# A change to a kernel

A Trainium2 kernel in Tile. Each change is traced through the code before it is run; then its result is given, and at the end why.

## The inputs

From the reference program:

~~~python
D_MODEL = 1024
BATCH = 1
SEQ = 256
DEPTH = 1
CHUNK = 64
Q_BLOCK = 2 * CHUNK
HEAD_DIM = 64
CONV_CH = 256
CONV_W = 3
SB_HEADS = 6
FOX_HEADS = 6
SB_DIM = SB_HEADS * HEAD_DIM
FOX_DIM = FOX_HEADS * HEAD_DIM
D_MIX = CONV_CH + SB_DIM + FOX_DIM
D_IN = 3 * CONV_CH + 3 * SB_DIM + 3 * FOX_DIM + FOX_HEADS
N_MOD = 6
N_EXPERTS = 32
TOP_K = 4
D_EXPERT = D_MODEL
SWIGLU_ALPHA = 1.702
SWIGLU_LIMIT = 7.0
EPS = 1e-6
kernel_name = 'hybrid_conv_stickbreak_fox_moe_adaln'
_drawn_inputs = setup_inputs
def setup_inputs(seed: int = 0) -> dict:
    key = jax.random.key(seed)
    ks = jax.random.split(key, 24)
    nrm = jax.random.normal
    f32 = jnp.float32
    L, D, E = DEPTH, D_MODEL, N_EXPERTS
    return {
        'x': nrm(ks[0], (BATCH, SEQ, D), f32),
        'c': nrm(ks[1], (BATCH, D), f32),
        'norm1_g': 1.0 + 0.05 * nrm(ks[2], (L, D), f32),
        'w_ada': 0.5 * D ** -0.5 * nrm(ks[3], (L, D, N_MOD * D), f32),
        'b_ada': 0.02 * nrm(ks[4], (L, N_MOD * D), f32),
        'w_in': D ** -0.5 * nrm(ks[5], (L, D, D_IN), f32),
        'conv_w': CONV_W ** -0.5 * nrm(ks[6], (L, CONV_W, CONV_CH), f32),
        'sb_q_g': 1.0 + 0.05 * nrm(ks[7], (L, HEAD_DIM), f32),
        'sb_k_g': 1.0 + 0.05 * nrm(ks[8], (L, HEAD_DIM), f32),
        'fox_q_g': 1.0 + 0.05 * nrm(ks[9], (L, HEAD_DIM), f32),
        'fox_k_g': 1.0 + 0.05 * nrm(ks[10], (L, HEAD_DIM), f32),
        'fox_f_b': 2.0 + 0.5 * nrm(ks[11], (L, FOX_HEADS), f32),
        'out_norm_g': 1.0 + 0.05 * nrm(ks[12], (L, D_MIX), f32),
        'w_out': D_MIX ** -0.5 * nrm(ks[13], (L, D_MIX, D), f32),
        'norm2_g': 1.0 + 0.05 * nrm(ks[14], (L, D), f32),
        'router_w': D ** -0.5 * nrm(ks[15], (L, D, E), f32),
        'router_b': 0.01 * nrm(ks[16], (L, E), f32),
        'w_mlp1': D ** -0.5 * nrm(ks[17], (L, E, D, 2 * D_EXPERT), f32),
        'b_mlp1': 0.01 * nrm(ks[18], (L, E, 2 * D_EXPERT), f32),
        'w_mlp2': D_EXPERT ** -0.5 * nrm(ks[19], (L, E, D_EXPERT, D), f32),
        'b_mlp2': 0.01 * nrm(ks[20], (L, E, D), f32),
    }
def setup_inputs(seed=0):
    import zlib
    import numpy as np
    out = dict(_drawn_inputs(seed))
    spreads = {}
    factors = {'sb_q_g': 5.896,
     'sb_k_g': 6.644,
     'fox_q_g': 6.262,
     'fox_k_g': 5.046,
     'router_b': 3.484,
     'b_mlp1': 28.214,
     'b_mlp2': 34.867}
    for name, (base, spread) in spreads.items():
        noise = np.random.default_rng([zlib.crc32(name.encode()), seed]).standard_normal(out[name].shape)
        drawn = base * np.exp(spread * noise) if base else spread * noise
        out[name] = __import__('jax').numpy.asarray(drawn.astype(out[name].dtype))
    for name, factor in factors.items():
        out[name] = (out[name] * factor).astype(out[name].dtype)
    return out
~~~

## The kernel

This version passes the check below.

~~~python
from contextlib import ExitStack, nullcontext
import concourse.bass as bass
import concourse.tile as tile
from concourse import mybir
from concourse.masks import make_identity
from concourse._compat import with_exitstack
F32 = mybir.dt.float32
F32R = mybir.dt.float32r
BF16 = mybir.dt.bfloat16
I32 = mybir.dt.int32
U32 = mybir.dt.uint32
AF = mybir.ActivationFunctionType
ALU = mybir.AluOpType
AX = mybir.AxisListType
PSUM = bass.MemoryType.PSUM
P = 128
D = 1024
KD = D // P
S = 256
NT = S // P
NE = 32
TOPK = 4
HD = 64
EPS = 1e-6
BIG = -1.0e30
CH = 2048
KINDS = {"l": 5, "h": 8, "x": 2, "c": 3}
RING = "xcclhhhhhhcxhhllll"
CAP = 64
MORE = ((64, 32), (96, 64), (160, 64), (224, 32))
C_C, C_N1, C_N2, C_ON, C_CW, C_G = 0, 8, 16, 24, 32, 38
C_FB, C_RB, C_BC = 42, 48, 80
NP1 = 128
NB = 3 * D
def bcast(ap, n):
    return ap.rearrange("p (a o) -> p a o", o=1).to_broadcast([ap.shape[0], ap.shape[1], n])
@with_exitstack
def trunk(ctx: ExitStack, tc: tile.TileContext, x_d, p1_d, p2_d, be_d, ada_d, win_d, wout_d, w1_d, w2_d, out_d):
    nc = tc.nc
    const = ctx.enter_context(tc.tile_pool(name="const", bufs=1))
    ring = ctx.enter_context(tc.tile_pool(name="ring", bufs=2))
    tmp = ctx.enter_context(tc.tile_pool(name="tmp", bufs=2))
    sm = ctx.enter_context(tc.tile_pool(name="sm", bufs=2))
    psA = ctx.enter_context(tc.tile_pool(name="psA", bufs=2, space=PSUM))
    psB = ctx.enter_context(tc.tile_pool(name="psB", bufs=2, space=PSUM))
    def big(kind, name):
        return ring.tile([P, CH], F32, tag=kind, bufs=KINDS[kind], name=name)
    def t4(name):
        return tmp.tile([P, 1536], F32, tag="t4", bufs=1, name=name)
    def t2k(name, dtype=F32):
        return tmp.tile([P, 512], dtype, tag="t2", name=name)
    def t4o(name):
        return tmp.tile([P, 1024], F32, tag="o", name=name)
    def t1k(name):
        return sm.tile([P, 256], F32, tag="aT", bufs=4, name=name)
    def pa(name):
        return psA.tile([P, 2, 512], F32, tag="A", name=name)
    def pj(name):
        return psB.tile([P, 512], F32, tag="J", name=name)
    def pb(name):
        return psB.tile([P, 512], F32, tag="B", name=name)
    last = []
    def mm(out, lhsT, rhs, start, stop):
        last[:] = [nc.tensor.matmul(out, lhsT, rhs, start=start, stop=stop, skip_group_check=True).ins]
    def turn(out, in_):
        last[:] = [nc.tensor.transpose(out, in_, ident).ins]
    def queue(*stages):
        for stage in stages:
            with tc.issue_after(last[0]) if last else nullcontext():
                stage()
    def mm3(out, lhsT, rhs, start, stop):
        for i, j in ((0, 0), (0, 1), (1, 0)):
            mm(out, lhsT[i].bitcast(F32R), rhs[j].bitcast(F32R), start and i + j == 0, stop and i == 1)
    def load(src, name, p=P):
        t = big("l", name)[0:p, 0:src.shape[1]]
        nc.sync.dma_start(t, src)
        return t
    def split(t, name):
        hi, lo = big("h", f"{name}h"), big("h", f"{name}l")
        for i in range(2):
            cs = slice(i * CH // 2, (i + 1) * CH // 2)
            nc.scalar.copy(hi[:, cs].bitcast(F32R), t[:, cs])
            nc.vector.tensor_tensor(lo[:, cs].bitcast(F32R), t[:, cs], hi[:, cs], op=ALU.subtract)
        return hi, lo
    def view(pair, pattern, **kw):
        return tuple(t.rearrange(pattern, **kw) for t in pair)
    nc.scalar.preload_act_table_set("natural_log_exp_and_others")
    p1 = const.tile([P, NP1], F32, name="p1")
    nc.scalar.dma_start(p1, p1_d)
    xr = const.tile([P, NT, D], F32, name="xr")
    nc.sync.dma_start(xr, x_d.rearrange("(t p) d -> p t d", p=P))
    fw, ba, rw = (t1k(n) for n in ("fw", "ba", "rw"))
    ident = const.tile([P, P], F32, name="ident")
    make_identity(nc, ident)
    ident3 = const.tile([3 * NE, NE], BF16, name="ident3")
    for i in range(3):
        r = slice(i * NE, (i + 1) * NE)
        nc.vector.tensor_copy(ident3[r, :], ident[r, r])
    one = const.tile([P, 1], F32, name="one")
    nc.vector.memset(one, 1.0)
    masks = big("c", "masks").rearrange("p (n c) -> p n c", c=P)
    nones, LT, NGE, zero, BD = (masks[:, i, :] for i in range(5))
    ONGT = masks[:, 5:7, :]
    NSB = masks[:, 7:10, :]
    NFX = masks[:, 10:13, :]
    ones = ONGT[:, 0, :]
    nc.vector.memset(ones, 1.0)
    nc.vector.memset(nones, -1.0)
    nc.vector.memset(zero, 0.0)
    def keep(out, src, fill, sign, op):
        nc.gpsimd.affine_select(out=out, in_=src, compare_op=op, fill=fill, base=0,
                                pattern=[[-sign, P]], channel_multiplier=sign)
    LE = const.tile([P, P], F32, name="LE")
    keep(LE, ones, 0.0, -1, ALU.is_ge)
    keep(LT, ones, 0.0, -1, ALU.is_gt)
    keep(NGE, nones, 0.0, 1, ALU.is_ge)
    keep(ONGT[:, 1, :], ones, 0.0, 1, ALU.is_gt)
    GT = ONGT[:, 1, :]
    for t, sign, op in ((NSB, -1, ALU.is_gt), (NFX, 1, ALU.is_ge)):
        nc.vector.memset(t[:, 1, :], 0.0)
        for b in (0, 2):
            keep(t[:, b, :], zero, BIG, sign, op)
    nc.vector.memset(BD, 0.0)
    nc.vector.memset(BD[0:64, 0:64], 1.0)
    nc.vector.memset(BD[64:128, 64:128], 1.0)
    SEL = const.tile([P, 1], F32, name="SEL")
    nc.vector.memset(SEL, 0.0)
    for j in range(4):
        nc.vector.memset(SEL[32 * j:32 * j + 1, :], 1.0)
    SELE = const.tile([P, NE], F32, name="SELE")
    for j in range(4):
        r = slice(32 * j, 32 * j + 32)
        nc.vector.tensor_copy(SELE[r, :], ident[r, r])
    SEL6 = SELE[:, 0:6]
    slots = const.tile([P, CAP + 32], F32, name="slots")
    iote = const.tile([P, NE], F32, name="iote")
    for t, base in ((slots, 1), (iote, 0)):
        n = t.shape[1]
        ints = t2k(f"iota{base}", I32)[:, 0:n]
        nc.gpsimd.iota(ints, pattern=[[1, n]], base=base, channel_multiplier=0)
        nc.vector.tensor_copy(t, ints)
    epsc = const.tile([P, 1], F32, name="epsc")
    nc.vector.memset(epsc, EPS)
    def rsqrt_mean(out, in_, n):
        nc.scalar.activation(out, in_, AF.Ln, scale=1.0 / n, bias=epsc)
        nc.scalar.activation(out, out, AF.Exp, scale=-0.5)
    hT2 = tuple(big("c", f"hT{i}").rearrange("p (k s) -> p k s", k=KD) for i in "hl")
    ada, win, wout, raw = {}, {}, {}, {}
    order = "a0 a4 w0 a1 a5 w6 a2 a6 a3 a7 p0 w1 w7 p1 p2 w2 w3 a8 a12 w4 a9 a16 w5 a10 a13 w8 a11 a17 b0 w9 a14 a18 w10 b1 a20 a15 w11 a19 a21 a22 a23 o0 o1 o2 o3"
    for name in order.split():
        kind, c = name[0], int(name[1:])
        if kind == "p":
            nc.sync.dma_start((fw, ba, rw)[c], p2_d[c])
        elif kind == "b":
            raw[c] = load(be_d[:, 2 * D * c:min(NB, 2 * D * c + 2 * D)], name, 3 * NE)
        else:
            tiles, src = {"a": (ada, ada_d), "w": (win, win_d), "o": (wout, wout_d)}[kind]
            tiles[c] = load(src[c], name)
    parts = {}
    silu = const.tile([P, KD], F32, name="silu")
    nc.scalar.activation(silu, p1[:, C_C:C_C + KD], AF.Exp, scale=-1.0)
    nc.vector.tensor_scalar(silu, silu, 1.0, None, op0=ALU.add)
    nc.vector.reciprocal(silu, silu)
    nc.vector.tensor_mul(silu, silu, p1[:, C_C:C_C + KD])
    def ada_pe(c, ps):
        w = ada[c].rearrange("p (k n) -> p k n", k=KD)
        for h in range(2):
            for j in range(4):
                k = 2 * j + h
                mm(ps[32 * j:32 * j + 32, :], silu[:, k:k + 1].to_broadcast([P, 32]), w[:, k, :], h == 0, h == 1)
    def ada_dve(c):
        w = ada[c].rearrange("p (k n) -> p k n", k=KD)
        part = sm.tile([P, 256], F32, tag="partp", bufs=3, name=f"part{c}")
        nc.vector.tensor_scalar(part, w[:, 0], silu[:, 0:1], None, op0=ALU.mult)
        for k in range(1, KD):
            nc.vector.scalar_tensor_tensor(part, w[:, k], silu[:, k:k + 1], part, op0=ALU.mult, op1=ALU.add)
        return part
    def ada_cols(m, c, cols, gain, ps, parts, add):
        for i, part in enumerate(parts):
            for j in range(2):
                mm(ps[:, 2 * i + j:2 * i + j + 1], part[:, j * P:(j + 1) * P], add, True, True)
        cs = slice(2 * c, 2 * c + 2)
        bias = p1[:, C_BC + 8 * m:C_BC + 8 * m + 16].rearrange("p (m k) -> p m k", m=2)
        nc.vector.tensor_tensor(cols[:, :, cs], ps.rearrange("p (m k) -> p m k", m=2), bias[:, :, cs], op=ALU.add)
        nc.vector.scalar_tensor_tensor(cols[:, 1, cs], cols[:, 1, cs], 1.0, p1[:, gain + 2 * c:gain + 2 * c + 2],
                                       op0=ALU.add, op1=ALU.mult)
    xn = big("x", "xn").rearrange("p (t d) -> p t d", t=NT)
    hT = big("x", "hT").rearrange("p (k s) -> p k s", k=KD)
    for t in range(NT):
        ss = sm.tile([P, 1], F32, tag="ss", name=f"n1ss{t}")
        nc.scalar.activation(t4(f"n1j{t}")[:, 0:D], xr[:, t, :], AF.Square, accum_out=ss)
        rsqrt_mean(ss, ss, D)
        nc.vector.tensor_scalar(xn[:, t, :], xr[:, t, :], ss, None, op0=ALU.mult)
    ts1 = const.tile([P, 2, KD], F32, name="ts1")
    t1, s1 = ts1[:, 0, :], ts1[:, 1, :]
    turned1 = {}
    def turn1(c):
        turned1[c] = pb(f"hTps{c}").rearrange("p (k s) -> p k s", k=2)
        for i in range(2):
            for t in range(NT):
                k = 2 * c + i
                turn(turned1[c][:, i, t * P:(t + 1) * P], xn[:, t, k * P:(k + 1) * P])
    def ada1(c):
        parts[c] = pa(f"adaps{c}"), t2k(f"part{c}").rearrange("p (m n) -> p m n", m=2)
        ps, part = parts[c]
        for m in range(2):
            ada_pe(4 * m + c, ps[:, m, 0:256])
        nc.scalar.copy(part, ps[:, :, 0:256])
    def modulated1(c):
        ps, part = parts.pop(c)
        ada_cols(0, c, ts1, C_N1, ps[:, 0, 256:260], (part[:, 0, :], part[:, 1, :]), SEL)
        for i in range(2):
            k = 2 * c + i
            tr = turned1[c][:, i, :]
            nc.vector.tensor_scalar(hT[:, k, :], tr, s1[:, k:k + 1], t1[:, k:k + 1], op0=ALU.mult, op1=ALU.add)
            nc.scalar.copy(hT2[0][:, k, :].bitcast(F32R), hT[:, k, :])
            nc.vector.tensor_tensor(hT2[1][:, k, :].bitcast(F32R), hT[:, k, :], hT2[0][:, k, :], op=ALU.subtract)
    gains = const.tile([P, 4], F32, name="gains")
    nc.vector.tensor_copy(gains, p1[:, C_G:C_G + 4])
    for j in (0, 2):
        nc.vector.tensor_scalar(gains[:, j:j + 1], p1[:, C_G + j:C_G + j + 1], HD ** -0.5, None, op0=ALU.mult)
    class Proj:
        def __init__(self, c, ps=None):
            self.c, self.ps = c, pj(f"pr{c}") if ps is None else ps
            self.w = view(split(win[c], f"win{c}"), "p (k n) -> p k n", k=KD)
            self.k = 0
        def steps(self, n=KD):
            a, b = (hT2, self.w) if 6 <= self.c <= 8 else (self.w, hT2)
            for k in range(self.k, self.k + n):
                for j in range(2):
                    mm3(self.ps[:, j * S:(j + 1) * S], [x[:, k, j * P:(j + 1) * P] for x in a], [x[:, k, :] for x in b],
                        k == 0 and j == 0, k == KD - 1)
            self.k += n
            return self.ps
    def proj(c):
        return Proj(c).steps()
    def v_cols(ps, c):
        at = (c - 6) * S
        nc.scalar.copy(v[:, :, at:at + S], ps.rearrange("p (t n) -> p t n", t=NT))
    def qk_norm(ps, i):
        sq = t2k(f"qksq{i}")
        nc.scalar.activation(sq, ps, AF.Square)
        ps2 = pb(f"qkss{i}")
        mm(ps2, BD, sq, True, True)
        rsqrt_mean(sq, ps2, HD)
        mixer, pair = i // 3, i % 3
        for j in range(2):
            nc.vector.scalar_tensor_tensor(qk[mixer][:, 2 * pair + j, :], ps[:, j * S:(j + 1) * S],
                                           gains[:, 2 * mixer + j:2 * mixer + j + 1],
                                           sq[:, j * S:(j + 1) * S], op0=ALU.mult, op1=ALU.mult)
    def two(t):
        return t[:, 0:768].rearrange("p (h s) -> p h s", h=2), t[:, 1024:1792].rearrange("p (h s) -> p h s", h=2)
    def sb_scores(pair):
        q, k = qk[0][:, 2 * pair, :], qk[0][:, 2 * pair + 1, :]
        ps = pa(f"sb{pair}")
        for blk in range(2):
            for j in range(2):
                r = slice(64 * j, 64 * j + 64)
                if blk == 0:
                    mm(ps[:, j, 0:256], k[r, 0:P], q[r, :], True, False)
                else:
                    mm(ps[:, j, 256:384], k[r, P:S], q[r, P:S], False, True)
        z = ps[:, :, 0:384]
        e, r = two(big("h", f"sbt{pair}"))
        nc.scalar.activation(e, z, AF.Abs)
        nc.scalar.activation(e, e, AF.Exp, scale=-1.0)
        nc.scalar.activation(e, e, AF.Ln, bias=1.0)
        nc.vector.scalar_tensor_tensor(r, z, 0.0, e, op0=ALU.max, op1=ALU.add)
        for b in (0, 2):
            blk_ = r[:, :, b * P:(b + 1) * P]
            nc.vector.tensor_mul(blk_, blk_, LT.rearrange("p (o s) -> p o s", o=1).to_broadcast([P, 2, P]))
        return ps, e, r
    def sb_weights(ps, e, r):
        for j in range(2):
            mm(ps[:, j, 0:384], NGE, r[:, j, :], False, False)
            mm(ps[:, j, P:S], nones, r[:, j, 256:384], False, True)
        for j in range(2):
            nc.vector.tensor_tensor(e[:, j, :], ps[:, j, 0:384], NSB.rearrange("p b s -> p (b s)"), op=ALU.add)
        nc.scalar.activation(e, e, AF.Exp)
        return e
    def values(w, chunk):
        ps = pb(f"pv{chunk}")
        head = 2 * (chunk - 2)
        for t in range(NT):
            for j in range(2):
                o = ps[64 * j:64 * j + 64, 0:256] if t == 0 else ps[64 * j:64 * j + 64, P:S]
                rhs = w[:, j, 0:256] if t == 0 else w[:, j, 256:384]
                mm(o, v[:, t, (head + j) * HD:(head + j + 1) * HD], rhs, t == 0, t == 1)
        sq = t4o(f"hn{chunk}")
        nc.scalar.copy(sq[:, 512:512 + S], ps[:, 0:S])
        nc.scalar.activation(sq[:, 0:S], sq[:, 512:512 + S], AF.Square)
        return sq
    def head_norm(sq, chunk):
        ps = pb(f"hnps{chunk}")
        mm(ps[:, 0:S], BD, sq[:, 0:S], True, True)
        rsqrt_mean(sq[:, 256:256 + S], ps[:, 0:S], HD)
        nc.vector.scalar_tensor_tensor(yT[:, chunk, :], sq[:, 512:512 + S], p1[:, C_ON + chunk:C_ON + chunk + 1],
                                       sq[:, 256:256 + S], op0=ALU.mult, op1=ALU.mult)
    logf = const.tile([P, NT, 6], F32, name="logf")
    def forget_gate():
        ps = pb("flog")
        for h in range(2):
            for j in range(4):
                k = 2 * j + h
                mm(ps[32 * j:32 * j + 32, :S], fw[:, 32 * k:32 * k + 32], hT[:, k, :], h == 0, h == 1)
        part = sm.tile([P, 256], F32, tag="part", name="flogp")
        nc.scalar.copy(part, ps[:, :S])
        ps = pb("flogt")
        for t in range(NT):
            mm(ps[:, 8 * t:8 * t + 6], part[:, t * P:(t + 1) * P], SEL6, True, True)
        f = sm.tile([P, NT, 6], F32, tag="f", name="f")
        g = sm.tile([P, NT, 6], F32, tag="f", name="g")
        nc.vector.tensor_tensor(f, ps[:, 0:16].rearrange("p (t n) -> p t n", t=NT)[:, :, 0:6],
                                p1[:, C_FB:C_FB + 6].rearrange("p (o n) -> p o n", o=1).to_broadcast([P, NT, 6]),
                                op=ALU.add)
        nc.scalar.activation(g, f, AF.Abs)
        nc.scalar.activation(g, g, AF.Exp, scale=-1.0)
        nc.scalar.activation(g, g, AF.Ln, bias=1.0)
        nc.vector.scalar_tensor_tensor(logf, f, 0.0, g, op0=ALU.min, op1=ALU.subtract)
    def fox_scores(pair):
        q, k = qk[1][:, 2 * pair, :], qk[1][:, 2 * pair + 1, :]
        tt = big("h", f"fxt{pair}")
        fa = tt[:, 0:512].rearrange("p (j t s) -> p j t s", j=2, t=2)
        w = tt[:, 1024:1792].rearrange("p (h s) -> p h s", h=2)
        for j in range(2):
            for t in range(NT):
                nc.vector.tensor_scalar(fa[:, j, t, :], LE, logf[:, t, 2 * pair + j:2 * pair + j + 1], None, op0=ALU.mult)
        ps = pa(f"fx{pair}")
        for blk in range(2):
            for j in range(2):
                r = slice(64 * j, 64 * j + 64)
                if blk == 0:
                    mm(ps[:, j, 0:P], q[r, 0:P], k[r, 0:P], True, False)
                else:
                    mm(ps[:, j, P:384], q[r, P:S], k[r, :], False, False)
        for j in range(2):
            h = 2 * pair + j
            mm(ps[:, j, 0:P], fa[:, j, 0, :], GT, False, False)
            mm(ps[:, j, P:S], logf[:, 0, h:h + 1].to_broadcast([P, P]), GT, False, False)
            mm(ps[:, j, P:384], fa[:, j, 1, :], ONGT.rearrange("p b s -> p (b s)"), False, True)
        st = sm.tile([P, 2, 3, 2], F32, tag="st", name=f"st{pair}")
        for j in range(2):
            nc.vector.tensor_tensor(w[:, j, :], ps[:, j, 0:384], NFX.rearrange("p b s -> p (b s)"), op=ALU.add)
            for b, cols in ((0, slice(0, P)), (1, slice(P, 384))):
                nc.vector.tensor_reduce(st[:, j, 0, b:b + 1], w[:, j, cols], axis=AX.X, op=ALU.max)
            nc.vector.tensor_scalar(st[:, j, 0, :], st[:, j, 0, :], -1.0, None, op0=ALU.mult)
            for b, cols in ((0, slice(0, P)), (1, slice(P, 384))):
                nc.scalar.activation(w[:, j, cols], w[:, j, cols], AF.Exp, bias=st[:, j, 0, b:b + 1],
                                     accum_out=st[:, j, 1, b:b + 1])
            nc.vector.reciprocal(st[:, j, 2, :], st[:, j, 1, :])
            for b, cols in ((0, slice(0, P)), (1, slice(P, 384))):
                nc.vector.tensor_scalar(w[:, j, cols], w[:, j, cols], st[:, j, 2, b:b + 1], None, op0=ALU.mult)
        return tt, w
    def fox_weights(tt, w, pair):
        ps = pa(f"fxT{pair}")
        wT = tt[:, 0:768].rearrange("p (h s) -> p h s", h=2)
        for j in range(2):
            for b in range(3):
                turn(ps[:, j, b * P:(b + 1) * P], w[:, j, b * P:(b + 1) * P])
        nc.scalar.copy(wT, ps[:, :, 0:384])
        return wT
    def conv_taps(ps, b):
        tt = t4o(f"cvt{b}")
        nc.scalar.copy(tt[:, 0:S], ps[:, 0:S])
        vp = tt[:, 256:256 + S + 2]
        nc.vector.memset(vp[:, 0:2], 0.0)
        nc.vector.tensor_mul(vp[:, 2:], tt[:, 0:S], ps[:, S:2 * S])
        cw = p1[:, C_CW + 3 * b:C_CW + 3 * b + 3]
        y = sm.tile([P, S], F32, tag="part", name=f"cy{b}")
        nc.vector.tensor_scalar(y, vp[:, 0:S], cw[:, 0:1], None, op0=ALU.mult)
        nc.vector.scalar_tensor_tensor(y, vp[:, 1:S + 1], cw[:, 1:2], y, op0=ALU.mult, op1=ALU.add)
        nc.vector.scalar_tensor_tensor(y, vp[:, 2:S + 2], cw[:, 2:3], y, op0=ALU.mult, op1=ALU.add)
        return y
    def conv_out(ps, y, b):
        sq = t4o(f"hn{b}")
        nc.vector.tensor_mul(sq[:, 512:512 + S], y, ps[:, b * S:(b + 1) * S])
        nc.scalar.activation(sq[:, 0:S], sq[:, 512:512 + S], AF.Square)
        return sq
    g1 = sm.tile([P, D], F32, tag="xg", bufs=1, name="g1")
    g2 = const.tile([P, 512], F32, name="g2")
    g2q = const.tile([P, 256], F32, name="g2q")
    ts2 = const.tile([P, 2, KD], F32, name="ts2")
    t2, s2 = ts2[:, 0, :], ts2[:, 1, :]
    def rows(m, c):
        ps = pb(f"adaps{m}{c}")[:, 0:256]
        ada_pe(4 * m + c, ps)
        if m == 5 and c == 0:
            parts[m] = t4("part5")
        parts[m, c] = parts[m][:, 256 * c:256 * c + 256] if m == 5 else sm.tile([P, 256], F32, tag="part", name=f"part{m}{c}")
        nc.scalar.copy(parts[m, c], ps)
    def gate_row(m, c):
        ps = pb(f"row{m}{c}")[:, 0:256]
        row = c if m == 2 else 4 + c
        mm(ps, SEL.to_broadcast([P, P]), parts.pop((m, c)), True, False)
        mm(ps, ident[:, row:row + 1].to_broadcast([P, P]), ba, False, True)
        if m == 2:
            nc.scalar.copy(g1[:, 256 * c:256 * c + 256], ps)
        else:
            r = slice(0, 64) if c < 2 else slice(64, 128)
            nc.scalar.copy(g2[r, 256 * (c % 2):256 * (c % 2) + 256], ps[r, :])
            nc.scalar.copy(g2q[32 * c:32 * c + 32, :], ps[32 * c:32 * c + 32, :])
    def cols2(m, c):
        parts[m, c] = ada_dve(4 * m + c)
    def mod2(c):
        ada_cols(3, c, ts2, C_N2, pb(f"ac2{c}")[:, 0:4], [parts.pop((m, c)) for m in (3, 4)], one)
    ops = {}
    def out_proj(t, ks, first=False, last=False, ns=(0, 1)):
        if t not in ops:
            ops[t] = pa(f"op{t}")
        ps = ops[t]
        for i, k in enumerate(ks):
            for n in ns:
                mm(ps[:, n, :], yT[:, k, t * P:(t + 1) * P], wout[k // 2][:, k % 2 * D + n * 512:k % 2 * D + (n + 1) * 512],
                   first and i == 0, last and i == len(ks) - 1)
    be = const.tile([3 * NE, NB], BF16, name="be")
    def biases(i):
        r = raw[i]
        cs = slice(2 * D * i, 2 * D * i + r.shape[1])
        nc.scalar.copy(be[:, cs], r)
        for p in (2 * NE, NE):
            nc.vector.tensor_tensor(r[0:p], r[0:p], be[0:p, cs], op=ALU.subtract)
            nc.scalar.copy(be[0:p, cs], r[0:p])
    two_ps = pa("pr17")
    early = {}
    def begin(c, ps=None):
        early[c] = Proj(c, ps)
    def steps(c, n=KD):
        early[c].steps(n - early[c].k)
    queue(lambda: turn1(0),
          lambda: ada1(0),
          lambda: begin(0),
          lambda: turn1(1),
          lambda: modulated1(0),
          lambda: ada1(1),
          lambda: modulated1(1),
          lambda: begin(6),
          lambda: steps(0, 4),
          lambda: turn1(2),
          lambda: ada1(2),
          lambda: turn1(3),
          lambda: steps(6, 4),
          lambda: modulated1(2),
          lambda: ada1(3),
          lambda: steps(0, 6),
          lambda: modulated1(3),
          lambda: steps(6, 6),
          lambda: begin(1, two_ps[:, 0, :]),
          lambda: steps(1, 6),
          lambda: steps(0),
          lambda: steps(6),
          lambda: steps(1),
          lambda: begin(7, two_ps[:, 1, :]),
          lambda: steps(7))
    qk = [big(k, n).rearrange("p (i s) -> p i s", s=S) for k, n in (("x", "qkSB"), ("h", "qkFX"))]
    v = big("x", "v").rearrange("p (t n) -> p t n", t=NT)
    yT = big("h", "yT").rearrange("p (k s) -> p k s", k=KD)
    for t in (qk[1], yT):
        nc.vector.tensor_copy(t[:, 0, 0:1], one)
    forget_gate()
    qk_norm(early[0].ps, 0)
    v_cols(early[6].ps, 6)
    qk_norm(early[1].ps, 1)
    v_cols(early[7].ps, 7)
    a2 = proj(2)
    s0 = sb_scores(0)
    rows(2, 0)
    cols2(3, 0)
    a3 = proj(3)
    s1_ = sb_scores(1)
    qk_norm(a2, 2)
    gate_row(2, 0)
    rows(2, 1)
    w0 = sb_weights(*s0)
    cols2(4, 0)
    a4 = proj(4)
    qk_norm(a3, 3)
    d0 = values(w0, 2)
    gate_row(2, 1)
    rows(2, 2)
    mod2(0)
    w1 = sb_weights(*s1_)
    s2_ = sb_scores(2)
    cols2(3, 1)
    a5 = proj(5)
    head_norm(d0, 2)
    qk_norm(a4, 4)
    d1 = values(w1, 3)
    f0 = fox_scores(0)
    gate_row(2, 2)
    rows(2, 3)
    w2 = sb_weights(*s2_)
    cols2(4, 1)
    a8 = proj(8)
    head_norm(d1, 3)
    qk_norm(a5, 5)
    v_cols(a8, 8)
    d2 = values(w2, 4)
    gate_row(2, 3)
    mod2(1)
    f1 = fox_scores(1)
    x0 = fox_weights(*f0, 0)
    cols2(3, 2)
    a9 = proj(9)
    head_norm(d2, 4)
    d3 = values(x0, 5)
    y0 = conv_taps(a9, 0)
    f2 = fox_scores(2)
    x1 = fox_weights(*f1, 1)
    cols2(4, 2)
    biases(0)
    rows(5, 0)
    a10 = proj(10)
    head_norm(d3, 5)
    d4 = values(x1, 6)
    y1 = conv_taps(a10, 1)
    mod2(2)
    rows(5, 1)
    x2 = fox_weights(*f2, 2)
    cols2(3, 3)
    biases(1)
    a11 = proj(11)
    head_norm(d4, 6)
    d5 = values(x2, 7)
    rows(5, 2)
    d6 = conv_out(a11, y0, 0)
    cols2(4, 3)
    out_proj(0, (2, 3), first=True)
    head_norm(d5, 7)
    head_norm(d6, 0)
    rows(5, 3)
    d7 = conv_out(a11, y1, 1)
    out_proj(0, (4, 5))
    head_norm(d7, 1)
    mod2(3)
    out_proj(0, (6, 7, 0, 1), last=True)
    xn2 = const.tile([P, NT, D], F32, name="xn2")
    lg = const.tile([P, NT, NE], F32, name="lg")
    top = const.tile([P, NT, 8], F32, name="top")
    idx = const.tile([P, NT, 8], U32, name="idx")
    idf = const.tile([P, NT, 8], F32, name="idf")
    tw = const.tile([P, NT, 8], F32, name="tw")
    rs = const.tile([P, NT, 3], F32, name="rs")
    mask = const.tile([P, NT, NE], F32, name="mask")
    gate = const.tile([P, NT, NE], F32, name="gate")
    ss2 = const.tile([P, NT, 2], F32, name="ss2")
    def residual(t, n):
        cs = slice(512 * n, 512 * n + 512)
        y = t2k(f"n2j{t}{n}")
        nc.vector.tensor_mul(y, ops[t][:, n, :], g1[:, cs])
        nc.vector.tensor_add(xr[:, t, cs], xr[:, t, cs], y)
        nc.scalar.activation(y, xr[:, t, cs], AF.Square, accum_out=ss2[:, t, n:n + 1])
    rstd2 = const.tile([P, NT], F32, name="rstd2")
    def norm2(t):
        r = rstd2[:, t:t + 1]
        nc.vector.tensor_add(r, ss2[:, t, 0:1], ss2[:, t, 1:2])
        rsqrt_mean(r, r, D)
        nc.scalar.activation(xn2[:, t, 0:512], xr[:, t, 0:512], AF.Copy, scale=r)
        nc.vector.tensor_scalar(xn2[:, t, 512:D], xr[:, t, 512:D], r, None, op0=ALU.mult)
    h2T = {}
    def turned2(t):
        h2T[t] = t4o(f"h2T{t}").rearrange("p (k s) -> p k s", k=KD)
        for b in range(2):
            ps = pb(f"h2ps{t}{b}")
            for i in range(4):
                k = 4 * b + i
                turn(ps[:, i * P:(i + 1) * P], xr[:, t, k * P:(k + 1) * P])
            o = h2T[t][:, 4 * b:4 * b + 4, :]
            ps = ps.rearrange("p (k s) -> p k s", k=4)
            if b:
                nc.vector.tensor_copy(o, ps)
            else:
                nc.scalar.copy(o, ps)
    def route(t):
        ps = pb(f"lg{t}")
        for h in range(2):
            for j in range(4):
                k = 4 * h + j
                mm(ps[32 * j:32 * j + 32, 0:P], rw[:, NE * k:NE * (k + 1)], h2T[t][:, k, :], h == 0, h == 1)
        part = sm.tile([P, 256], F32, tag="part", name=f"lgp{t}")
        nc.scalar.copy(part[:, 0:P], ps[:, 0:P])
        ps = pb(f"lgt{t}")
        mm(ps[:, 0:NE], part[:, 0:P], SELE, True, True)
        nc.vector.scalar_tensor_tensor(lg[:, t, :], ps[:, 0:NE], rstd2[:, t:t + 1], rc, op0=ALU.mult, op1=ALU.add)
        nc.vector.max(top[:, t, :], lg[:, t, :])
        nc.vector.max_index(idx[:, t, :], top[:, t, :], lg[:, t, :])
        nc.vector.tensor_copy(idf[:, t, :], idx[:, t, :])
        for i in range(TOPK):
            which = idf[:, t, i:i + 1]
            if i == 0:
                nc.vector.tensor_scalar(mask[:, t, :], iote, which, None, op0=ALU.is_equal)
            else:
                nc.vector.scalar_tensor_tensor(mask[:, t, :], iote, which, mask[:, t, :], op0=ALU.is_equal, op1=ALU.add)
    def gates(t):
        nc.vector.tensor_scalar(rs[:, t, 0:1], top[:, t, 0:1], -1.0, None, op0=ALU.mult)
        nc.scalar.activation(tw[:, t, 0:TOPK], top[:, t, 0:TOPK], AF.Exp, bias=rs[:, t, 0:1],
                             accum_out=rs[:, t, 1:2])
        nc.vector.reciprocal(rs[:, t, 2:3], rs[:, t, 1:2])
        nc.vector.tensor_scalar(tw[:, t, 0:TOPK], tw[:, t, 0:TOPK], rs[:, t, 2:3], None, op0=ALU.mult)
        for i in range(TOPK):
            which = idf[:, t, i:i + 1]
            w = tw[:, t, i:i + 1]
            if i == 0:
                nc.vector.tensor_scalar(gate[:, t, :], iote, which, w, op0=ALU.is_equal, op1=ALU.mult)
            else:
                gi = sm.tile([P, NE], F32, tag="gi", name=f"gi{t}{i}")
                nc.vector.tensor_scalar(gi, iote, which, w, op0=ALU.is_equal, op1=ALU.mult)
                nc.vector.tensor_add(gate[:, t, :], gate[:, t, :], gi)
    rc = const.tile([P, NE], F32, name="rc")
    ps = pb("rc")
    for k in range(KD):
        mm(ps[:, 0:NE], t2[:, k:k + 1].to_broadcast([P, P]), rw[:, NE * k:NE * (k + 1)], k == 0, k == KD - 1)
    nc.vector.tensor_tensor(rc, ps[:, 0:NE], p1[:, C_RB:C_RB + NE], op=ALU.add)
    rwk = rw.rearrange("p (k n) -> p k n", k=KD)
    nc.vector.tensor_tensor(rwk, rwk, bcast(s2, NE), op=ALU.mult)
    for n in range(2):
        residual(0, n)
    pos = const.tile([P, NT, NE], F32, name="pos")
    def place(t):
        ps = pb(f"pos{t}")[:, 0:NE]
        if t:
            mm(ps, one.to_broadcast([P, P]), mask[:, 0, :], True, False)
        mm(ps, LE, mask[:, t, :], t == 0, True)
        nc.vector.tensor_tensor(pos[:, t, :], ps, mask[:, t, :], op=ALU.mult)
    def onehot(oh, base, m, es, pos):
        at = slots[:, base:base + m].rearrange("p (o c) -> p o c", o=1).to_broadcast([P, len(es), m])
        nc.vector.tensor_tensor(oh, at, bcast(pos[:, es[0]:es[0] + len(es)], m), op=ALU.is_equal)
    def gather(ps, oh, t, w):
        for k in range(KD):
            mm(ps[:, k * w:(k + 1) * w], xn2[:, t, k * P:(k + 1) * P], oh.rearrange("p e c -> p (e c)"),
               t == 0 and k * w % 512 == 0, t == NT - 1)
    def modulated2(xg, ps, w):
        for k in range(KD):
            o = xg[:, k].rearrange("p e c -> p (e c)")
            if k % 2:
                nc.vector.tensor_scalar(o, ps[:, k * w:(k + 1) * w], s2[:, k:k + 1], t2[:, k:k + 1],
                                        op0=ALU.mult, op1=ALU.add)
            else:
                nc.scalar.activation(o, ps[:, k * w:(k + 1) * w], AF.Identity, scale=s2[:, k:k + 1], bias=t2[:, k:k + 1])
    def slots_first(sc, og, name):
        ps = pb(f"og{name}")
        for t in range(NT):
            turn(ps[:, t * P:(t + 1) * P], og[:, t].rearrange("p e c -> p (e c)"))
        nc.scalar.copy(sc, ps[:, 0:S])
    ready = {}
    class Prepare:
        def __init__(self, e):
            self.e = e
            self.oh = sm.tile([P, NT, 2, CAP], F32, tag="part", name=f"oh{e}")
            self.ps = pa(f"xg{e}").rearrange("p b m -> p (b m)")
        def half(self, t):
            onehot(self.oh[:, t], 0, CAP, [self.e, self.e + 1], pos[:, t])
            gather(self.ps, self.oh[:, t], t, 2 * CAP)
        def rest(self):
            e = self.e
            xg = sm.tile([P, KD, 2, CAP], F32, tag="xg", bufs=1, name=f"xg{e}")
            modulated2(xg, self.ps, 2 * CAP)
            og = sm.tile([P, NT, 2, CAP], F32, tag="partp", bufs=3, name=f"og{e}")
            ox = sm.tile([P, NT, 2, 32], F32, tag="ox", name=f"ox{e}")
            sc = sm.tile([P, S], F32, tag="sc", name=f"sc{e}")
            for t in range(NT):
                if e == 0:
                    gates(t)
                onehot(ox[:, t], CAP, 32, [e, e + 1], pos[:, t])
                nc.vector.tensor_tensor(og[:, t], self.oh[:, t], bcast(gate[:, t, e:e + 2], CAP), op=ALU.mult)
            slots_first(sc, og, e)
            for i in range(2):
                ready[e + i] = xg[:, :, i, :], sc, ox[:, :, i, :]
    def prepare(e):
        p = Prepare(e)
        for t in range(NT):
            p.half(t)
        p.rest()
    out_proj(1, range(KD), True, True, (0,))
    turned2(0)
    norm2(0)
    residual(1, 0)
    out_proj(1, range(0, 4), True, False, (1,))
    route(0)
    out_proj(1, range(4, KD), False, True, (1,))
    residual(1, 1)
    place(0)
    p0 = Prepare(0)
    turned2(1)
    p0.half(0)
    norm2(1)
    route(1)
    for c in range(4):
        gate_row(5, c)
    place(1)
    p0.half(1)
    ps = pb("cnt")
    for t in range(NT):
        mm(ps[0:1, 0:NE], one, mask[:, t, :], t == 0, t == NT - 1)
    cnt = const.tile([1, NE], I32, name="cnt")
    p0.rest()
    nc.vector.tensor_copy(cnt, ps[0:1, 0:NE])
    w1s, w2s = {}, {}
    todo = [(e, i) for e in range(NE) for i in range(12)]
    def prefetch(n):
        for _ in range(min(n, len(todo))):
            e, i = todo.pop(0)
            t = big(RING[(12 * e + i) % len(RING)], f"we{e}_{i}")
            nc.sync.dma_start(t, w1_d[e, i] if i < 8 else w2_d[e, i - 8])
            (w1s if i < 8 else w2s).setdefault(e, []).append(t)
    prefetch(len(RING))
    def inner(x, m):
        c = P // m // 2
        return x.rearrange("p (h s c n) -> p h c s n", h=2, s=2, c=c), c
    def first(u, e, G, xg, m, name, a=None):
        n = 512 * m // P
        jobs = [(ident3[:, e:e + 1].to_broadcast([3 * NE, m]), be[:, G * D:(G + 1) * D])]
        for k in range(KD):
            jobs.append((xg[:, k], w1s[e][4 * G + k // 2][:, k % 2 * D:(k % 2 + 1) * D]))
        for i, (lhsT, w) in enumerate(jobs):
            w, c = inner(w, m)
            for q in range(P // m):
                mm(u[m * q:m * q + m, 0:2 * n].rearrange("p (s n) -> p s n", s=2), lhsT, w[:, q // c, q % c],
                   i == 0, i == KD)
        t = t2k(f"sw{name}")
        gl, sg = t[:, 0:n], t[:, n:2 * n]
        if a is None:
            a = sm.tile([P, 256], F32, tag="partp", bufs=3, name=f"a{name}")
        ln = a[:, 0:n]
        nc.vector.tensor_scalar(gl, u[:, 0:n], 7.0, None, op0=ALU.min)
        nc.scalar.activation(sg, gl, AF.Sigmoid, scale=1.702)
        nc.vector.tensor_scalar(ln, u[:, n:2 * n], 7.0, -7.0, op0=ALU.min, op1=ALU.max)
        nc.vector.scalar_tensor_tensor(ln, ln, 1.0, gl, op0=ALU.add, op1=ALU.mult)
        nc.vector.tensor_mul(ln, ln, sg)
        return ln
    def turned(ln, m, aT, name):
        n = 512 * m // P
        ps = pb(f"aT{name}")
        for j in range(n // P):
            turn(ps[:, j * P:(j + 1) * P], ln[:, j * P:(j + 1) * P])
        nc.scalar.copy(aT.rearrange("p j s -> p (j s)"), ps[:, 0:n])
    def second(ps, e, G, aT, m):
        n = D * m // P
        jobs = [] if G else [(ident3[:, e:e + 1].to_broadcast([3 * NE, m]), be[:, 2 * D:3 * D])]
        k = 4 * G
        for q in range(P // m):
            for j in range(n // 2 // P):
                jobs.append((aT[:, j, m * q:m * q + m], w2s[e][k // 2][:, k % 2 * D:(k % 2 + 1) * D]))
                k += 1
        for i, (lhsT, w) in enumerate(jobs):
            for q in range(P // m):
                mm(ps[m * q:m * q + m, 0:n], lhsT, w[:, q * n:(q + 1) * n], G == 0 and i == 0, G == 1 and i == len(jobs) - 1)
    def scatter(o, sc, name):
        for t in range(NT):
            y = pa(f"y{name}_{t}")
            for h in range(2):
                mm(y[:, h, :], sc[:, t * P:(t + 1) * P], o[:, h * 512:h * 512 + 512], True, True)
            nc.vector.tensor_add(xr[:, t, :], xr[:, t, :], y.rearrange("p h m -> p (h m)"))
    def gather32(xg, oh, name):
        ps = pb(f"xg{name}")[:, 0:256]
        for t in range(NT):
            x = xn2[:, t, :].rearrange("p (k q i) -> p q k i", k=KD, q=4)
            for q in range(4):
                mm(ps[32 * q:32 * q + 32, :].rearrange("p (k i) -> p k i", k=KD), oh[:, t], x[:, q], t == 0, t == 1)
        nc.vector.transpose(xg.rearrange("p k c -> p (k c)"), ps)
        nc.vector.tensor_tensor(xg, xg, bcast(s2, 32), op=ALU.mult)
        nc.vector.tensor_tensor(xg, xg, bcast(t2, 32), op=ALU.add)
    def more(e, base, m):
        name = f"{e}_{base}"
        n, c = D * m // P, P // m
        ov = t4(f"ov{name}")
        a, sc = ov[:, 0:256], ov[:, 256:512]
        xg = ov[:, 512:512 + KD * m].rearrange("p (k c) -> p k c", k=KD)
        aT = ov[:, 1024:1024 + KD * m].rearrange("p (g j s) -> p g j s", g=2, s=P)
        og = ov[:, 1024:1280].rearrange("p (t e c) -> p t e c", t=NT, e=c)
        if base == CAP:
            oh = ready[e][2]
        else:
            oh = ov[:, 0:NT * m].rearrange("p (t e c) -> p t e c", t=NT, e=1)
            past = sm.tile([P, NT, 1], F32, tag="past", bufs=1, name=f"past{name}")
            nc.vector.tensor_scalar(past, pos[:, :, e:e + 1], float(base), None, op0=ALU.subtract)
            for t in range(NT):
                onehot(oh[:, t], 0, m, [0], past[:, t])
            oh = oh[:, :, 0, :]
        if m == 32:
            gather32(xg, oh, name)
        else:
            ps = pa(f"xg{name}").rearrange("p b m -> p (b m)")
            for t in range(NT):
                gather(ps, oh[:, t].rearrange("p (e c) -> p e c", e=1), t, m)
            modulated2(xg.rearrange("p k (e c) -> p k e c", e=1), ps, m)
        for t in range(NT):
            nc.vector.tensor_scalar(og[:, t], oh[:, t:t + 1, :].to_broadcast([P, c, m]), gate[:, t, e:e + 1], None, op0=ALU.mult)
        slots_first(sc, og, name)
        us = pa(f"u{name}")
        for G in range(2):
            turned(first(us[:, G, :], e, G, xg, m, f"{name}_{G}", a), m, aT[:, G], f"{name}_{G}")
        ps = pa(f"o{name}")[:, 0, :]
        for G in range(2):
            second(ps, e, G, aT[:, G], m)
        o = ov[:, 512:512 + n]
        nc.vector.tensor_mul(o, ps[:, 0:n], g2 if c == 2 else g2q)
        for t in range(NT):
            for i in range(c // 2):
                y = pa(f"y{name}_{t}{i}")
                for h in range(2):
                    r = slice(m * (2 * i + h), m * (2 * i + h) + m)
                    mm(y[:, h, 0:n], sc[r, t * P:(t + 1) * P], o[r, :], True, True)
                x = xr[:, t, 2 * i * n:2 * (i + 1) * n].rearrange("p (h n) -> p h n", h=2)
                nc.vector.tensor_add(x, x, y[:, :, 0:n])
    def if_more(n_e, e, blocks=MORE):
        with tc.If(n_e > blocks[0][0]):
            more(e, *blocks[0])
            if blocks[1:]:
                if_more(n_e, e, blocks[1:])
    late = None
    for e in range(NE):
        if e:
            prefetch(4)
        xg, sc, _ = ready[e]
        aT = [sm.tile([P, 2, P], F32, tag="aT", bufs=4, name=f"aT{e}_{G}") for G in range(2)]
        with tc.issue_after(last[0]) if e else nullcontext():
            a = first(pj(f"u{e}_0"), e, 0, xg, CAP, f"{e}_0")
        if late:
            scatter(*late)
        turned(a, CAP, aT[0], f"{e}_0")
        a = first(pj(f"u{e}_1"), e, 1, xg, CAP, f"{e}_1")
        if e % 2 and e + 1 < NE:
            prepare(e + 1)
        ps = pj(f"o{e}")
        if e:
            second(ps, e, 0, aT[0], CAP)
        n_e = nc.values_load(cnt[0:1, e:e + 1], min_val=0, max_val=S)
        if_more(n_e, e)
        if e == 0:
            second(ps, e, 0, aT[0], CAP)
        prefetch(8)
        turned(a, CAP, aT[1], f"{e}_1")
        second(ps, e, 1, aT[1], CAP)
        if e % 2 == 0:
            o = t4o(f"o{e}")
        for h in range(2):
            r = slice(64 * h, 64 * h + 64)
            nc.vector.tensor_mul(o[64 * (e % 2):64 * (e % 2) + 64, 512 * h:512 * h + 512], ps[r, :], g2[r, :])
        late = (o, sc, str(e)) if e % 2 else None
        del w1s[e], w2s[e]
    scatter(*late)
    nc.sync.dma_start(out_d.rearrange("(t p) d -> p t d", p=P), xr)
def _layout(inp):
    import numpy as np
    f = {k: np.asarray(v) for k, v in inp.items()}
    def cols(v, n=P):
        return v.reshape(-1, n).T
    def rows(v, n):
        return np.broadcast_to(v.reshape(1, -1), (P, n))
    def pad(v):
        return np.concatenate([v, np.zeros((P - v.shape[0], v.shape[1]), np.float32)], 0)
    w_in = f["w_in"][0]
    twice = lambda v: np.concatenate([v, v]).reshape(P, 1)
    fw = np.concatenate([w_in[:, 3072:], np.zeros((D, 26), np.float32)], axis=1)
    fw = fw.reshape(KD, P, 32).transpose(1, 0, 2).reshape(P, KD * 32)
    p1 = np.concatenate([
        cols(f["c"][0]), cols(f["norm1_g"][0]), cols(f["norm2_g"][0]), cols(f["out_norm_g"][0]),
        f["conv_w"][0].reshape(3, 2, P).transpose(2, 1, 0).reshape(P, 6),
        twice(f["sb_q_g"][0]), twice(f["sb_k_g"][0]), twice(f["fox_q_g"][0]), twice(f["fox_k_g"][0]),
        rows(f["fox_f_b"][0], 6), rows(f["router_b"][0], NE),
        cols(f["b_ada"][0]),
    ], axis=1)
    b1 = f["b_mlp1"][0].reshape(NE, 4, 256, 2).transpose(0, 1, 3, 2).reshape(NE, 2 * D)
    be = np.concatenate([np.concatenate([b1, f["b_mlp2"][0]], axis=1)] * 3)
    rw = f["router_w"][0].reshape(KD, P, NE).transpose(1, 0, 2).reshape(P, KD * NE)
    ba = pad(f["b_ada"][0].reshape(6, 4, 256)[2::3].reshape(8, 256))
    w1 = f["w_mlp1"][0].reshape(NE, KD // 2, 2, P, 2, 2, 256, 2)
    w1 = w1.transpose(0, 4, 1, 3, 2, 5, 7, 6).reshape(NE, 8, P, CH)
    pick = []
    for m in range(2):
        q0 = 768 + m * 1152
        for pr in range(3):
            pick += [(q0 + 128 * pr, 128), (q0 + 384 + 128 * pr, 128)]
    pick += [(768 + 768, 384), (1920 + 768, 384)]
    pick += [(256, 128), (512, 128), (384, 128), (640, 128), (0, 256)]
    win = np.concatenate([w_in[:, a:a + n] for a, n in pick], axis=1)
    def blocks(w, n):
        return w.reshape(KD, P, -1, n).transpose(2, 1, 0, 3).reshape(-1, P, KD * n)
    return {
        "x": f["x"][0], "p1": p1, "p2": np.stack([fw, ba, rw]), "be": be,
        "ada": blocks(f["w_ada"][0], 256), "win": blocks(win, 256),
        "wout": f["w_out"][0].reshape(4, 2, P, D).transpose(0, 2, 1, 3).reshape(4, P, CH),
        "w1": w1,
        "w2": f["w_mlp2"][0].reshape(NE, 4, 2, P, D).transpose(0, 1, 3, 2, 4).reshape(NE, 4, P, CH),
    }
def kernel(**inputs):
    import numpy as np
    import concourse.bacc as bacc
    from concourse.bass_utils import run_bass_kernel_spmd
    arrays = {f"in_{k}": np.ascontiguousarray(v) for k, v in _layout(inputs).items()}
    nc = bacc.Bacc("TRN2", target_bir_lowering=False, num_devices=1)
    args = [nc.dram_tensor(k, v.shape, mybir.dt.from_np(v.dtype), kind="ExternalInput").ap() for k, v in arrays.items()]
    args.append(nc.dram_tensor("out", (S, D), F32, kind="ExternalOutput").ap())
    with tile.TileContext(nc) as tc:
        trunk(tc, *args)
    r = run_bass_kernel_spmd(nc, [arrays], core_ids=[0])
    return r.results[0]["out"].reshape(1, S, D)
~~~

## The check

Each version is built for the chip and then run in the instruction-level simulator with its race detector on. The run must end, and the outputs must be finite and agree with the reference within bounds. A version can fail by a data race, a semaphore race, a deadlock, NaN or inf, wrong values, a read of memory that it has not written, or a refusal by the build. The simulator fills memory that was never written with NaN and refuses most reads of bytes that still belong to an earlier tile. Tile gives a tile its slot at its first write; tiles of one tag take their slots in the order in which the code first writes them, while other ready work may be reordered; a deadlock over slots is found when the kernel is built.

## Change 1, to the kernel above

~~~diff
--- before.py
+++ after.py
@@ -25,7 +25,7 @@
 BIG = -1.0e30
 CH = 2048
 KINDS = {"l": 5, "h": 8, "x": 2, "c": 3}
-RING = "xcclhhhhhhcxhhllll"
+RING = "llccchhhhhhxhhlllx"
 CAP = 64
 MORE = ((64, 32), (96, 64), (160, 64), (224, 32))
 C_C, C_N1, C_N2, C_ON, C_CW, C_G = 0, 8, 16, 24, 32, 38
@@ -71,8 +71,8 @@
     def mm3(out, lhsT, rhs, start, stop):
         for i, j in ((0, 0), (0, 1), (1, 0)):
             mm(out, lhsT[i].bitcast(F32R), rhs[j].bitcast(F32R), start and i + j == 0, stop and i == 1)
-    def load(src, name, p=P):
-        t = big("l", name)[0:p, 0:src.shape[1]]
+    def load(src, name, p=P, kind="l"):
+        t = big(kind, name)[0:p, 0:src.shape[1]]
         nc.sync.dma_start(t, src)
         return t
     def split(t, name):
@@ -145,8 +145,12 @@
         nc.scalar.activation(out, in_, AF.Ln, scale=1.0 / n, bias=epsc)
         nc.scalar.activation(out, out, AF.Exp, scale=-0.5)
     hT2 = tuple(big("c", f"hT{i}").rearrange("p (k s) -> p k s", k=KD) for i in "hl")
+    xn = big("x", "xn").rearrange("p (t d) -> p t d", t=NT)
+    hT = big("x", "hT").rearrange("p (k s) -> p k s", k=KD)
+    qkSB = big("x", "qkSB")
+    v = big("x", "v").rearrange("p (t n) -> p t n", t=NT)
     ada, win, wout, raw = {}, {}, {}, {}
-    order = "a0 a4 w0 a1 a5 w6 a2 a6 a3 a7 p0 w1 w7 p1 p2 w2 w3 a8 a12 w4 a9 a16 w5 a10 a13 w8 a11 a17 b0 w9 a14 a18 w10 b1 a20 a15 w11 a19 a21 a22 a23 o0 o1 o2 o3"
+    order = "a0 a4 w0 a1 a5 w6 a2 a6 a3 a7 p0 w1 w7 p1 p2 w2 w3 a8 a12 w4 a9 a16 w5 a10 a13 w8 a11 a17 b0 w9 a14 a18 w10 b1 o0 a20 a15 w11 a19 a21 a22 a23 o1 o2 o3"
     for name in order.split():
         kind, c = name[0], int(name[1:])
         if kind == "p":
@@ -155,7 +159,7 @@
             raw[c] = load(be_d[:, 2 * D * c:min(NB, 2 * D * c + 2 * D)], name, 3 * NE)
         else:
             tiles, src = {"a": (ada, ada_d), "w": (win, win_d), "o": (wout, wout_d)}[kind]
-            tiles[c] = load(src[c], name)
+            tiles[c] = load(src[c], name, kind="x" if name == "o0" else "l")
     parts = {}
     silu = const.tile([P, KD], F32, name="silu")
     nc.scalar.activation(silu, p1[:, C_C:C_C + KD], AF.Exp, scale=-1.0)
@@ -184,8 +188,6 @@
         nc.vector.tensor_tensor(cols[:, :, cs], ps.rearrange("p (m k) -> p m k", m=2), bias[:, :, cs], op=ALU.add)
         nc.vector.scalar_tensor_tensor(cols[:, 1, cs], cols[:, 1, cs], 1.0, p1[:, gain + 2 * c:gain + 2 * c + 2],
                                        op0=ALU.add, op1=ALU.mult)
-    xn = big("x", "xn").rearrange("p (t d) -> p t d", t=NT)
-    hT = big("x", "hT").rearrange("p (k s) -> p k s", k=KD)
     for t in range(NT):
         ss = sm.tile([P, 1], F32, tag="ss", name=f"n1ss{t}")
         nc.scalar.activation(t4(f"n1j{t}")[:, 0:D], xr[:, t, :], AF.Square, accum_out=ss)
@@ -451,8 +453,7 @@
           lambda: steps(1),
           lambda: begin(7, two_ps[:, 1, :]),
           lambda: steps(7))
-    qk = [big(k, n).rearrange("p (i s) -> p i s", s=S) for k, n in (("x", "qkSB"), ("h", "qkFX"))]
-    v = big("x", "v").rearrange("p (t n) -> p t n", t=NT)
+    qk = [t.rearrange("p (i s) -> p i s", s=S) for t in (qkSB, big("h", "qkFX"))]
     yT = big("h", "yT").rearrange("p (k s) -> p k s", k=KD)
     for t in (qk[1], yT):
         nc.vector.tensor_copy(t[:, 0, 0:1], one)
~~~

### Trace

**Step 1. The hunks.**
- `RING` becomes `"llccchhhhhhxhhlllx"`. It alters which tag each expert weight chunk uses.
- `load` gains `kind="l"`, passed to `big`. It touches the tag only.
- `xn`, `hT`, `qkSB` and `v` get their `big("x", ...)` calls before the load loop. Tag `x` has `KINDS["x"] = 2` slots.
- `order` moves `o0` to just after `b1`, ahead of `a20`.
- The loop's `load` gives `o0` tag `x`, and everything else `l`.
- The old `xn`/`hT` calls are removed, and `qk`/`v` are built from the early handles.

**Step 2. RING counts.** The new string is l2, c3, h6, x1, h2, l3, x1, which is 18 characters: l5, c3, h8, x2. The old string also gives x2, c3, l5, h8. `KINDS` is 5, 8, 2, 3, so one lap of the ring uses each slot once. Indexing is `(12 * e + i) % len(RING)` with length 18. Trip e=0 takes indices 0 to 11 (llccchhhhhhx). Trip e=1 starts at 12 (hhlllx) and wraps to 0. Every chunk is [128, 2048] F32, so no shape changes. The count is consistent.

**Step 3. Names and shapes.** `load(src[c], name, kind=...)` leaves `p=P`. `wout` chunks are [128, 2048], so `[0:p, 0:src.shape[1]]` covers the tile. `b` loads still pass `3 * NE` as p. `qkSB` is a raw [P, 2048] tile, later rearranged with s=256 to eight rows. `v` has t=2, n=1024. `NT` and `KD` are module constants. `xn` is used in the norm loop after its definition. No name is missing and no engine operand changes. Space is unchanged, since the tags and `bufs` are the same.

**Step 4. Does moving the `big("x")` calls reserve slots?** By the stated rule a tile gets its slot at its first write, and tiles of one tag are first written in code order. The first writes in tag `x`, in code order, are therefore:
1. `o0`, by `nc.sync.dma_start(t, src)` in the load loop;
2. `xn`, by `nc.vector.tensor_scalar(xn[:, t, :], xr[:, t, :], ss, ...)` in the loop after it;
3. `hT`, by `nc.vector.tensor_scalar(hT[:, k, :], tr, ...)` in `modulated1(0)`;
4. `qkSB`, in `qk_norm(early[0].ps, 0)`;
5. `v`, in `v_cols(early[6].ps, 6)`.

The early calls write nothing. The kernel has a device for claiming slots early, `nc.vector.tensor_copy(t[:, 0, 0:1], one)` on `qk[1]` and `yT`, but no such write was added for `xn`, `hT`, `qkSB` or `v`. So `o0` stands first in the tag.

**Step 5. When can `o0` be written?** Its DMA is on the sync queue after a long list of `l` loads. Before it in `order` come a0 a4 w0 a1 a5 (the five `l` slots), then w6 and many more, up to b1. The sixth `l` tile, `w6`, needs a slot freed. `a0` and `a4` are read by `ada_pe(0)` and `ada_pe(4)` in `ada1(0)`. The queue puts `turn1(0)` before that stage, and each stage is traced under `tc.issue_after(last[0])`, with `last` starting empty. `ada1(0)` follows `turn1(0)` on TensorE through that edge.

`turn1(0)` reads `xn[:, t, k * P:(k + 1) * P]`. If `xn` may be first written only after `o0`, then `turn1(0)` waits for `o0`, `o0` waits for `w6` and the others, `w6` waits for `a0`'s release, and that waits for `ada1(0)`, behind `turn1(0)`. This is a cycle already, given the order rule.

**Step 6. Is that cycle dependent on how strictly the order is held?** Suppose the `xn` write only needed a free slot, with `o0` taking its own when it comes. Two cases remain.

Case a: `o0` holds one slot and `xn` the other. `hT` then needs `xn` or `o0` released. `o0`'s last reader is in `out_proj`, through `wout[k // 2]` for k = 0, 1, which is among the last trunk stages. `xn`'s last readers are the transposes of `turn1(3)`. Queue order is `modulated1(0)`, `ada1(1)`, `modulated1(1)`, `begin(6)`, `steps(0, 4)`, `turn1(2)`, `ada1(2)`, `turn1(3)`. `steps(0, 4)` reads `hT2`, which is copied from `hT[:, k, :]`, so it waits for `modulated1(0)`. `turn1(3)` is issued behind `steps(0, 4)` on TensorE. So `hT` waits for `xn`, `xn` for `turn1(3)`, that for `steps(0, 4)`, and that for `hT`: a second cycle, independent of the first.

Case b: `xn` and `hT` both come before `o0`, which then waits for one of them. That would run, but it contradicts the code order of first writes, in which `o0` precedes both.

**Step 7. Does the unchanged code show the contrast?** Before the change, tag `x` was written xn, hT, qkSB, v. `qkSB` took `xn`'s slot after `turn1(3)`, and `v` took `hT`'s after `forget_gate`, its last reader. Nothing in `x` depended on the load list. The change is what places a long-lived tile ahead of `xn`.

**Step 8. Suppose slots followed the `big()` calls.** Then the order is xn, hT, qkSB, v, o0. `o0` waits for `qkSB`, last read in `sb_scores(2)`. Loads behind it start at `a20`. Those before `sb_scores(2)` need only w0 to w4 and w6, w7, p0, p1, a0 to a9, a12 and a16, all ahead of `o0`. It would run in that reading, and values would match since `wout[0]` holds the same data. The reading conflicts with the first-write rule.

**Step 9. Remaining places.** The ring's `c` chunks, indices 2 to 4, take slots of `masks` and the two `hT2` tiles. All their readers are earlier in code (`fox_scores`, `head_norm`, `proj(11)`), so the swap waits on releases that come. The first ring `x`, index 11, follows `v` and `o0` likewise. `wout[0]` is read only after its DMA, through the tile dependency. No race, bad value or stale read appears.

**Step 10. Weighing.** The slot order o0, xn, hT in a two-slot tag gives two separate cycles: one through the `l` slots and the sync queue, one through `hT` and `turn1(3)`. Both follow from code order and not from timing, and would be found at the build as a slot deadlock before any value exists. The only doubt is whether the early `big()` calls count. The forecast is a deadlock.

Verdict before the run: it deadlocks (chance of passing: 8 in 100).

### Result

The version deadlocked.

~~~text
DeadlockException: Deadlock detected!
Tile hT_142 (needed by I-303, InstTensorScalarPtr from kernel.py::217) is waiting for a slot of tag 'x' of pool 'ring' (bufs=2); all of that tag's slots are held by o0_210, xn_141.
Tile qkFX_623 (needed by I-625, InstTensorCopy from kernel.py::459) is waiting for a slot of tag 'h' of pool 'ring' (bufs=8); all of that tag's slots are held by win0h_286, win0l_287, win1h_491, win1l_492, win6h_341, win6l_342, win7h_569, win7l_570.
Tile w3_174 (needed by I-175, InstDMACopy from kernel.py::76) is waiting for a slot of tag 'l' of pool 'ring' (bufs=5); all of that tag's slots are held by a2_157, a3_161, a6_159, a7_163, w2_172.
If the tiles on a line above must be live at the same time, raise bufs= for their tag or give some of them another tag.
  line 895, in kernel: with tile.TileContext(nc) as tc:
~~~

## Trying a fix

Steps 4 and 6, case a, found this fault: hT_142, needed by I-303, finds both slots of tag 'x' held by o0_210 and xn_141. The waits of qkFX_623 and w3_174 follow. The `o0` load must be traced after `v`'s first write.

~~~diff
--- before.py
+++ after.py
@@ -151,5 +151,5 @@
     v = big("x", "v").rearrange("p (t n) -> p t n", t=NT)
     ada, win, wout, raw = {}, {}, {}, {}
-    order = "a0 a4 w0 a1 a5 w6 a2 a6 a3 a7 p0 w1 w7 p1 p2 w2 w3 a8 a12 w4 a9 a16 w5 a10 a13 w8 a11 a17 b0 w9 a14 a18 w10 b1 o0 a20 a15 w11 a19 a21 a22 a23 o1 o2 o3"
+    order = "a0 a4 w0 a1 a5 w6 a2 a6 a3 a7 p0 w1 w7 p1 p2 w2 w3 a8 a12 w4 a9 a16 w5 a10 a13 w8 a11 a17 b0 w9 a14 a18 w10 b1 a20 a15 w11 a19 a21 a22 a23 o1 o2 o3"
     for name in order.split():
         kind, c = name[0], int(name[1:])
@@ -160,5 +160,5 @@
         else:
             tiles, src = {"a": (ada, ada_d), "w": (win, win_d), "o": (wout, wout_d)}[kind]
-            tiles[c] = load(src[c], name, kind="x" if name == "o0" else "l")
+            tiles[c] = load(src[c], name)
     parts = {}
     silu = const.tile([P, KD], F32, name="silu")
@@ -461,4 +461,5 @@
     qk_norm(early[0].ps, 0)
     v_cols(early[6].ps, 6)
+    wout[0] = load(wout_d[0], "o0", kind="x")
     qk_norm(early[1].ps, 1)
     v_cols(early[7].ps, 7)
~~~

First writes in tag `x` become xn, hT, qkSB, v, o0. The load can take `qkSB`'s slot after `sb_scores(2)`, before `out_proj` reads `wout[0]`; the two ring chunks follow on releases of `v` and `o0`. Space and slot counts stay the same, and the `l` order loses only `o0`. The remaining risk is a slot cycle in the new `RING` order that the first deadlock hid, though one lap still matches `KINDS`. Passing is likely. Chance of passing: 88 in 100.

The patched version passed the check.

The patched version passed, which confirms that the slot cycle is gone and that the new `RING` hid no second one; it was not run on a chip. The patch cures the fault and gives up only `o0`'s place before `a20` in the code. "the `l` order loses only `o0`": in the failing version `o0` had tag `x`, so the `l` order is unchanged. "must be traced after `v`'s first write" is more than the message shows: it shows only that `o0` may not take a slot ahead of `hT` here. The line after `v`'s first write is the one that was run.

## Why change 1 failed

Tag `x` has two slots (`"x": 2`), and Tile hands them out in the code order of first writes, a rule stated in the check. With `o0` first, `o0` keeps one slot until `out_proj` has read it and `xn` keeps the other until `turn1(3)`. That stage stands behind `steps(0, 4)`, which reads `hT2`, copied from `hT`, so `hT` can never get a slot.

Before the change this held: `o0` had tag `l`, and the trunk's `x` tiles were only xn, hT, qkSB and v, each freed by work already within reach.

On a chip. The build stops while the instructions are being ordered, so no program exists and nothing reaches a chip.

The trace in hindsight. Step 6, case a, decided it: its two holders are those the message names.

Step 5 is false: "`o0` waits for `w6` and the others", "This is a cycle already". `xn_141` holds a slot, and `a0`, `a4`, `a1` and `a5` are absent from the `l` holders, so the first stages were ordered. `o0`'s DMA comes after `w3`'s in the code, yet `o0` held its slot while `w3` still waited for one, so its first write did not wait for the `l` loads as step 5 says.

Step 10 repeats this in "two separate cycles"; the message shows one, around `hT`.

Step 7's "Nothing in `x` depended on the load list" is too broad: `hT` is computed with `s1` and `t1`, which come from the `a` loads, and `qkSB` and `v` come from the `w` loads. What holds is that none of these four tiles was itself filled by that list.

Step 8 says that the loads before `sb_scores(2)` "need only" those up to `a9`, with `a12` and `a16`. `rows(2, 2)` stands before it too and reads `a10`, which is also ahead of `o0`, so the step's conclusion is untouched.

The result settles the doubt in steps 8 and 10: the early `big()` calls do not set the slot order. Step 8's order is the one that the patched version gets by moving the write.

To carry over. When a load is moved into a tag shared with working tiles, list that tag's first writes in code order and check, for each tile first written after the load, that some slot is freed without waiting for that tile. A load may stand early if the other slots can still turn over while it holds its own; moving only the `big()` calls does not change the slot order.
